# A change to a kernel

A Trainium2 kernel in Tile. Each change is traced through the code before it is run; then its result is given, and at the end why.

## The inputs

From the reference program:

~~~python
D_MODEL = 2048
BATCH = 1
SEQ = 256
DEPTH = 1
MIX_WIDTH = D_MODEL
ATTN_WIDTH = MIX_WIDTH // 2
CONV_WIDTH = MIX_WIDTH - ATTN_WIDTH
DIFF_HEAD_DIM = 64
DIFF_V_DIM = 2 * DIFF_HEAD_DIM
N_DIFF_HEADS = ATTN_WIDTH // DIFF_V_DIM
IN_COLS = 3 * ATTN_WIDTH + 2 * CONV_WIDTH
CONV_KERNEL = 31
D_FF = 5632
ROPE_THETA = 10000.0
Q_BLOCK = 128
RMS_EPS = 1e-6
LN_EPS = 1e-5
FFN_RESIDUAL_WEIGHT = 0.5
N_MOD = 9
POS_OFFSET_MAX = 1024
kernel_name = 'hybrid_diffattn_conformer_macaron_block'
_drawn_inputs = setup_inputs
def setup_inputs(seed: int = 0) -> dict:
    key = jax.random.key(seed)
    ks = jax.random.split(key, 32)
    f32 = jnp.float32
    D, F, L = D_MODEL, D_FF, DEPTH
    def nrm(k, shape, s):
        return jax.random.normal(k, shape, f32) * s
    gate_offset = jnp.repeat(jnp.tile(jnp.array([0.0, 0.0, 1.0], f32), 3), D)
    positions = (jnp.arange(SEQ, dtype=jnp.int32)[None, :]
                 + jax.random.randint(ks[2], (BATCH, 1), 0, POS_OFFSET_MAX, dtype=jnp.int32))
    return {
        'x': nrm(ks[0], (BATCH, SEQ, D), 1.0),
        'c': nrm(ks[1], (BATCH, D), 1.0),
        'positions': positions,
        'w_ada': nrm(ks[3], (L, D, N_MOD * D), 0.1 * D ** -0.5),
        'b_ada': nrm(ks[4], (L, N_MOD * D), 0.02) + gate_offset,
        'ffn1_norm': 1.0 + nrm(ks[5], (L, D), 0.02),
        'ffn1_w_gu': nrm(ks[6], (L, D, 2 * F), D ** -0.5),
        'ffn1_w_down': nrm(ks[7], (L, F, D), F ** -0.5),
        'mix_norm': 1.0 + nrm(ks[8], (L, D), 0.02),
        'w_in': nrm(ks[9], (L, D, IN_COLS), D ** -0.5),
        'q_norm': 1.0 + nrm(ks[10], (L, DIFF_HEAD_DIM), 0.02),
        'k_norm': 1.0 + nrm(ks[11], (L, DIFF_HEAD_DIM), 0.02),
        'lambda_q1': nrm(ks[12], (L, DIFF_HEAD_DIM), 0.1),
        'lambda_k1': nrm(ks[13], (L, DIFF_HEAD_DIM), 0.1),
        'lambda_q2': nrm(ks[14], (L, DIFF_HEAD_DIM), 0.1),
        'lambda_k2': nrm(ks[15], (L, DIFF_HEAD_DIM), 0.1),
        'subln': 1.0 + nrm(ks[16], (L, DIFF_V_DIM), 0.02),
        'conv_w': nrm(ks[17], (L, CONV_KERNEL, CONV_WIDTH), CONV_KERNEL ** -0.5),
        'conv_b': nrm(ks[18], (L, CONV_WIDTH), 0.02),
        'conv_ln_g': 1.0 + nrm(ks[19], (L, CONV_WIDTH), 0.02),
        'conv_ln_b': nrm(ks[20], (L, CONV_WIDTH), 0.02),
        'w_out': nrm(ks[21], (L, MIX_WIDTH, D), MIX_WIDTH ** -0.5),
        'ffn2_norm': 1.0 + nrm(ks[22], (L, D), 0.02),
        'ffn2_w_gu': nrm(ks[23], (L, D, 2 * F), D ** -0.5),
        'ffn2_w_down': nrm(ks[24], (L, F, D), F ** -0.5),
    }
def setup_inputs(seed=0):
    import zlib
    import numpy as np
    out = dict(_drawn_inputs(seed))
    spreads = {}
    factors = {'ffn1_norm': 5.569,
     'mix_norm': 3.45,
     'q_norm': 6.116,
     'k_norm': 6.576,
     'lambda_q2': 200.0,
     'subln': 155.055,
     'conv_b': 14.206,
     'conv_ln_g': 179.092,
     'conv_ln_b': 186.564,
     'ffn2_norm': 29.802,
     'lambda_q1': 3.284}
    for name, (base, spread) in spreads.items():
        noise = np.random.default_rng([zlib.crc32(name.encode()), seed]).standard_normal(out[name].shape)
        drawn = base * np.exp(spread * noise) if base else spread * noise
        out[name] = __import__('jax').numpy.asarray(drawn.astype(out[name].dtype))
    for name, factor in factors.items():
        out[name] = (out[name] * factor).astype(out[name].dtype)
    return out
~~~

## The kernel

This version passes the check below. Parts that the changes do not touch are left out, as marked.

~~~python
from collections import deque
from contextlib import ExitStack, nullcontext
import numpy as np
import concourse.bass as bass
import concourse.tile as tile
from concourse import mybir
from concourse._compat import with_exitstack
F32 = mybir.dt.float32
F32R = mybir.dt.float32r
BF16 = mybir.dt.bfloat16
I32 = mybir.dt.int32
AF = mybir.ActivationFunctionType
ALU = mybir.AluOpType
AX = mybir.AxisListType
P = 128
D = 2048
S = 256
NT = 2
KT = 16
F = 5632
NCH = 22
NFT = 44
H = 8
DH = 64
CK = 31
UNITS = 3
ADA_OUT = 0.8
PRE = 3
DVE_COLS = 4
AHEAD = 3
EXT = (1,) * 8 + (2,) * 4 + (3,) * 3
LOADS = [(0,), (1,), (2, 3), (4, 5), (6, 7)] + [(c,) for c in range(8, NCH)]
FIRST_ADA = (0, 0, 1, 1, 1, 1, 1, 0, 1, 1, 1, 1)
AGAIN = [4, 5, 6]
EARLY = [[3, 8, 9], [4, 5, 6], [7, 10, 11], [12, 13, 14]]
EARLY_3 = [13, 14]
TAPS = 7
RMS_EPS = 1e-6
LN_EPS = 1e-5
LAM_INIT = 0.8 - 0.6 * float(np.exp(-0.3 * 0))
NEG = -1e30
_COLS = {}
def _cols():
    pos = 0
    for name, n in (("c", KT), ("bada", 144), ("ident", P), ("n1", 16), ("nm", 16), ("n2", 16), ("convw", 8 * CK),
                    ("convb", 8), ("lng", 8), ("lnb", 8), ("subln", 1), ("qn", DH), ("kn", DH), ("lam", 4 * DH),
                    ("inv", 32), ("mask", P)):
        _COLS[name] = (pos, n)
        pos += n
    return pos
NCOLS = _cols()
@with_exitstack
def block_kernel(ctx: ExitStack, tc: tile.TileContext, x_in, pos_in, w_ada, small, w_gu1, w_dn1,
                 w_in, w_out, w_gu2, w_dn2, out):
    nc = tc.nc
    const = ctx.enter_context(tc.tile_pool(name="const", bufs=1))
    blkp = ctx.enter_context(tc.tile_pool(name="blkp", bufs=28))
    rawp = ctx.enter_context(tc.tile_pool(name="rawp", bufs=4))
    whp = ctx.enter_context(tc.tile_pool(name="whp", bufs=4))
    wlp = ctx.enter_context(tc.tile_pool(name="wlp", bufs=4))
    tmpp = ctx.enter_context(tc.tile_pool(name="tmpp", bufs=6))
    smp = ctx.enter_context(tc.tile_pool(name="smp", bufs=8))
    dramp = ctx.enter_context(tc.tile_pool(name="dramp", bufs=1, space=bass.MemoryType.DRAM))
    accp = ctx.enter_context(tc.tile_pool(name="accp", bufs=6, space=bass.MemoryType.PSUM))
    tpp = ctx.enter_context(tc.tile_pool(name="tpp", bufs=2, space=bass.MemoryType.PSUM))
    uid = [0]
    def nm(s):
        uid[0] += 1
        return f"{s}_{uid[0]}"
    def blk(shape, dtype=F32):
        return blkp.tile(shape, dtype, tag="blk", name=nm("blk"))
    def tmp(shape, dtype=F32):
        return tmpp.tile(shape, dtype, tag="tmp", name=nm("tmp"))
    def sm(shape, tag="sm"):
        return smp.tile(shape, F32, tag=tag, name=nm(tag))
    def acc_tile(shape=(P, 512)):
        return accp.tile(list(shape), F32, tag="acc", name=nm("acc"))
    def tp_tile(shape=(P, 512)):
        return tpp.tile(list(shape), F32, tag="tp", name=nm("tp"))
    cst = const.tile([P, NCOLS], F32, name="cst")
    pos_i = const.tile([P, NT], I32, name="pos_i")
    xall = const.tile([P, NT, D], F32, name="xall")
# ... lines 83 to 87 left out
    def col(name):
        p0, n = _COLS[name]
        return cst[:, p0:p0 + n]
    ident = col("ident")
    c_col = const.tile([P, KT], F32, name="c_col")
    identb = const.tile([P, P], BF16, name="identb")
    maskb = const.tile([P, P], BF16, name="maskb")
    half = const.tile([P, 8], F32, name="half")
    nc.gpsimd.memset(half, -0.5)
    nc.scalar.activation(out=c_col, in_=col("c"), func=AF.Silu)
    c_bc = const.tile([P, D], F32, name="c_bc")
    for i in range(4):
        pc = acc_tile()
# ... lines 101 to 103 left out
        nc.scalar.copy(out=c_bc[:, i * 512:(i + 1) * 512], in_=pc)
    def rstd_of(ss, n, count, eps):
        nc.vector.tensor_scalar(out=ss, in0=ss, scalar1=1.0 / count, scalar2=eps, op0=ALU.mult, op1=ALU.add)
        nc.gpsimd.tensor_tensor(out=ss, in0=ss, in1=half[:, :n], op=ALU.pow)
    bg = deque()
    def fill(n):
        while n > 0 and bg:
            bg.popleft()()
            n -= 1
    def drain():
        while bg:
            bg.popleft()()
    ada_cols = {}
    def ada(j):
        g = j // 8
        if g not in ada_cols:
            ada_cols[g] = const.tile([P, 8], F32, name=f"ada{g}")
        raw = rawp.tile([P, D], F32, tag="raw", name=nm("raw"))
        nc.sync.dma_start(out=raw, in_=w_ada[j])
        nc.vector.tensor_tensor_reduce(out=raw, in0=raw, in1=c_bc, scale=1.0, scalar=0.0, op0=ALU.mult,
                                       op1=ALU.add, accum_out=ada_cols[g][:, j % 8:j % 8 + 1])
        if j % 2 == 1:
            p0, o = _COLS["bada"][0] + j - 1, j % 8 - 1
            nc.vector.tensor_add(out=ada_cols[g][:, o:o + 2], in0=ada_cols[g][:, o:o + 2], in1=cst[:, p0:p0 + 2])
    ada_next = [2]
    credit = [0.0]
    def ada_until(j):
        while ada_next[0] < j:
            ada(ada_next[0])
            ada_next[0] += 1
    def ada_share(r, limit):
        credit[0] += r
        while credit[0] >= 1.0:
            credit[0] -= 1.0
            if ada_next[0] < limit:
                ada(ada_next[0])
                ada_next[0] += 1
    mods = {}
    scales = const.tile([P, 3 * KT], F32, name="scales")
    def modulation(base, k, norm):
        if (base, k) not in mods:
            j = base + 2 * k
            ada_until(j + 2)
            a = ada_cols[j // 8]
            G = scales[:, base // 3 + k:base // 3 + k + 1]
            nc.vector.scalar_tensor_tensor(out=G, in0=a[:, j % 8:j % 8 + 1], scalar=1.0, in1=col(norm)[:, k:k + 1],
                                           op0=ALU.add, op1=ALU.mult)
            mods[base, k] = (G, a[:, j % 8 + 1:j % 8 + 2])
        return mods[base, k]
    def first_modulation(between):
        ada_cols[0] = const.tile([P, 8], F32, name="ada0")
        p0 = _COLS["bada"][0]
        a = sm([P, 4], "adah")
        for i in range(2):
# ... lines 158 to 164 left out
            nc.vector.scalar_tensor_tensor(out=ada_cols[0][:, i:i + 1], in0=a[:, 2 * i:2 * i + 1],
                                           scalar=cst[:, p0 + i:p0 + i + 1], in1=a[:, 2 * i + 1:2 * i + 2],
                                           op0=ALU.add, op1=ALU.add)
            if i == 0:
                nc.vector.scalar_tensor_tensor(out=scales[:, 0:1], in0=ada_cols[0][:, 0:1], scalar=1.0,
                                               in1=col("n1")[:, 0:1], op0=ALU.add, op1=ALU.mult)
        mods[0, 0] = (scales[:, 0:1], ada_cols[0][:, 1:2])
    def gate(base, scale):
        ada_until(base + 16)
        g = sm([P, KT], "gate")
        for i in range(2):
            nc.vector.tensor_scalar(out=g[:, 8 * i:8 * i + 8], in0=ada_cols[base // 8 + i], scalar1=scale,
                                    scalar2=None, op0=ALU.mult)
        tp = tp_tile()
        nc.tensor.transpose(tp[:KT, :P], g, ident)
        row = tmp([KT, P])
        nc.scalar.copy(out=row, in_=tp[:KT, :P])
        line = dramp.tile([KT, P], F32, name=nm("gate_line"))
        nc.sync.dma_start(out=line, in_=row)
        res = []
        for pr in range(2):
            b = blk([P, 2, 512])
            src = line[8 * pr:8 * pr + 8, :].rearrange("k p -> (k p)").partition_broadcast(P)
            nc.sync.dma_start(out=b.rearrange("p a b -> p (a b)"), in_=src)
            res += [b[:, 0, :], b[:, 1, :]]
        return res
    w_dma = [None]
    def w_tile(src, held=False, ks=(0, 4), small_raw=False):
        k0, n = ks[0], ks[1] - ks[0]
        src = src.rearrange("p (k n) -> p k n", k=4)
        if not small_raw:
            raw = rawp.tile([P, 4, 512], F32, tag="raw", name=nm("raw"))
            w_dma[0] = nc.sync.dma_start(out=raw[:, :n, :], in_=src[:, k0:k0 + n, :])
        views = {}
        for h in range(0, n, 2):
            m = min(2, n - h)
            if small_raw:
                part = blk([P, 2, 512])
                w_dma[0] = nc.sync.dma_start(out=part[:, :m, :], in_=src[:, k0 + h:k0 + h + m, :])
                rw = part[:, :m, :]
            else:
                rw = raw[:, h:h + m, :]
            hi = blk([P, 2, 512], F32R) if held else whp.tile([P, 2, 512], F32R, tag="whi", name=nm("whi"))
            nc.scalar.copy(out=hi[:, :m, :], in_=rw)
            lo = blk([P, 2, 512], F32R) if held else wlp.tile([P, 2, 512], F32R, tag="wlo", name=nm("wlo"))
            nc.vector.tensor_sub(out=lo[:, :m, :], in0=rw, in1=hi[:, :m, :].bitcast(F32))
            for j in range(m):
                views[k0 + h + j] = (hi[:, j, :], lo[:, j, :])
        return lambda j: views[j]
    def w_first(cs):
        n = len(cs)
        raw = blk([P, 2, 512])
        w_dma[0] = nc.sync.dma_start(out=raw[:, :n, :], in_=w_gu1[cs[0]:cs[0] + n, 0].rearrange("c p n -> p c n")[:, :, :512])
        hi = whp.tile([P, 2, 512], F32R, tag="whi", name=nm("whi"))
        lo = wlp.tile([P, 2, 512], F32R, tag="wlo", name=nm("wlo"))
        nc.scalar.copy(out=hi[:, :n, :], in_=raw[:, :n, :])
        nc.vector.tensor_sub(out=lo[:, :n, :], in0=raw[:, :n, :], in1=hi[:, :n, :].bitcast(F32))
        return [lambda j, i=i: (hi[:, i, :], lo[:, i, :]) for i in range(n)]
    def mm3(acc, a, w, start, stop):
        ah, al = a
        wh, wl = w
        nc.tensor.matmul(acc, ah, wh, start=start, stop=False)
        nc.tensor.matmul(acc, ah, wl, start=False, stop=False)
        nc.tensor.matmul(acc, al, wh, start=False, stop=stop)
    def mm_tile(accs, w, act, k0, start, stop, ts=(0, 1), ks=(0, 4)):
        for j in range(*ks):
            for t in ts:
                mm3(accs[t], act(k0 + j, t), w(j), start and j == ks[0], stop and j == ks[1] - 1)
    def split_from_psum(tp, hi, lo):
        nc.scalar.copy(out=hi, in_=tp)
        nc.vector.tensor_sub(out=lo, in0=tp, in1=hi.bitcast(F32))
    def square_sum(n, t, dst, vec=False):
        q = tmp([P, 512])
        if vec:
            nc.vector.tensor_tensor_reduce(out=q, in0=x[n][:, t, :], in1=x[n][:, t, :], scale=1.0, scalar=0.0,
                                           op0=ALU.mult, op1=ALU.add, accum_out=dst[:, t, n:n + 1])
            return
        nc.scalar.activation(out=q, in_=x[n][:, t, :], func=AF.Square, accum_out=dst[:, t, n:n + 1])
    class Norm:
        def __init__(self, base, norm, ss_, dve_cols=2):
            self.base, self.norm, self.ss, self.dve_cols = base, norm, ss_, dve_cols
            self.r = [None] * NT
            self.hh, self.hl = [None] * 4, [None] * 4
            self.done = set()
        def rstd(self, t):
            r = sm([P, 1], "rstd")
            nc.vector.tensor_reduce(out=r, in_=self.ss[:, t, :], axis=AX.X, op=ALU.add)
            rstd_of(r, 1, D, RMS_EPS)
            self.r[t] = r
        def begin(self, kb, t, vec):
            if self.r[t] is None:
                self.rstd(t)
            if self.hh[kb] is None:
                self.hh[kb], self.hl[kb] = blk([P, 4, S], F32R), blk([P, 4, S], F32R)
            xn = tmp([P, 512])
            if vec:
                nc.vector.tensor_scalar(out=xn, in0=x[kb][:, t, :], scalar1=self.r[t], scalar2=None, op0=ALU.mult)
            else:
                nc.scalar.activation(out=xn, in_=x[kb][:, t, :], func=AF.Identity, scale=self.r[t])
            tp = tp_tile((P, 4, P))
            for j in range(4):
                nc.tensor.transpose(tp[:, j, :], xn[:, j * P:(j + 1) * P], ident)
            return tp, tmp([P, 4, P])
        def tile(self, src, hf, dst):
            k, ts = dst
            G, SH = modulation(self.base, k, self.norm)
            hi = self.hh[k // 4][:, k % 4, ts]
            nc.scalar.activation(out=hi, in_=src, func=AF.Identity, scale=G, bias=SH)
            nc.vector.tensor_scalar(out=hf, in0=src, scalar1=G, scalar2=SH, op0=ALU.mult, op1=ALU.add)
            self.last = nc.vector.tensor_sub(out=self.hl[k // 4][:, k % 4, ts], in0=hf, in1=hi.bitcast(F32))
        def begin_both(self):
            self.hh[0], self.hl[0] = blk([P, 4, S], F32R), blk([P, 4, S], F32R)
            tps = [tp_tile((P, 2, S)) for _ in range(2)]
            for t in range(NT):
                self.done.add((0, t))
                self.rstd(t)
                xn = tmp([P, 512])
                nc.scalar.activation(out=xn, in_=x[0][:, t, :], func=AF.Identity, scale=self.r[t])
                for j in range(4):
                    nc.tensor.transpose(tps[j // 2][:, j % 2, t * P:(t + 1) * P], xn[:, j * P:(j + 1) * P], ident)
            return [tps[j // 2][:, j % 2, :] for j in range(4)]
        def piece(self, kb, t, fine=False):
            if (kb, t) in self.done:
                return
            self.done.add((kb, t))
            tp, hf = self.begin(kb, t, fine)
            if fine:
                for j in range(4):
                    self.tile(tp[:, j, :], hf[:, j, :], (4 * kb + j, slice(t * P, (t + 1) * P)))
                return
            hi = self.hh[kb][:, :, t * P:(t + 1) * P]
            lo = self.hl[kb][:, :, t * P:(t + 1) * P]
            for j in range(4):
                G, SH = modulation(self.base, 4 * kb + j, self.norm)
                if j < self.dve_cols:
                    nc.vector.tensor_scalar(out=hf[:, j, :], in0=tp[:, j, :], scalar1=G, scalar2=SH, op0=ALU.mult,
                                            op1=ALU.add)
                else:
                    nc.scalar.activation(out=hf[:, j, :], in_=tp[:, j, :], func=AF.Identity, scale=G, bias=SH)
            nc.scalar.copy(out=hi, in_=hf)
            nc.vector.tensor_sub(out=lo, in0=hf, in1=hi.bitcast(F32))
        def act(self, k, t):
            sl_ = (slice(None), k % 4, slice(t * P, (t + 1) * P))
            return self.hh[k // 4][sl_], self.hl[k // 4][sl_]
    HOLD = 3
    HOLD_DN = 2
    def ffn(st, w_gu, w_dn, gate_base, ada_a, ada_b, nxt, again, early, early_3):
# ... lines 312 to 314 left out
        last_part = [None]
        def stage_a(c, w, accs, ts, n=4):
            mm_tile(accs, w, act, 0, True, True, ts, (0, n))
            if parts[c] is None:
                parts[c] = blk([P, NT, 512])
            for t in ts:
                last_part[0] = nc.scalar.copy(out=parts[c][:, t, :], in_=accs[t])
        def pieces(after=None):
            for kb in range(1, 4 if after and not any(e < 4 for e in ext) else 3):
                if ada_next[0] >= base + 8 * kb + 8:
                    with tc.issue_after(after.ins) if after else nullcontext():
                        for t in range(NT):
                            st.piece(kb, t)
        ext = [4] * NCH
        if not st.done:
            raws, begun = st.begin_both(), [0]
            ws = {}
            def load(i):
                cs = LOADS[i]
                if ext[cs[0]] == 1:
                    ws.update(zip(cs, w_first(cs)))
                else:
                    ws[cs[0]] = w_tile(w_gu[cs[0], 0], False, (0, ext[cs[0]]), ext[cs[0]] < 4)
            for c in range(NCH):
                ext[c] = EXT[c] if c < len(EXT) else 4
            def begin_ready():
                while begun[0] < 4 and base + 2 * begun[0] + 2 <= ada_next[0]:
                    st.tile(raws[begun[0]], tmp([P, S]), (begun[0], slice(0, S)))
                    begun[0] += 1
# ... lines 344 to 373 left out
        def segments(c, first, last):
            left = [(0, (ext[c], 4))] if first == 0 and ext[c] < 4 else []
            return left + [(pc, (0, 4)) for pc in range(max(first, 1), last)]
        def add_part(c, accs):
            for t in range(NT):
                nc.vector.tensor_add(out=parts[c][:, t, :], in0=accs[t], in1=parts[c][:, t, :])
# ... lines 380 to 412 left out
        def finish(c, accs):
            p = parts[c]
            tp = tp_tile((P, 2, S))
            for t in range(NT):
                nc.vector.tensor_add(out=p[:, t, :], in0=accs[t], in1=p[:, t, :])
                nc.scalar.activation(out=p[:, t, :256], in_=p[:, t, :256], func=AF.Silu)
                nc.vector.tensor_mul(out=p[:, t, 256:], in0=p[:, t, :256], in1=p[:, t, 256:])
                for i in range(2):
                    nc.tensor.transpose(tp[:, i, t * P:(t + 1) * P], p[:, t, 256 + i * P:256 + (i + 1) * P], ident)
            a = blk([P, 2, 2, S], F32R)
            split_from_psum(tp, a[:, 0], a[:, 1])
            aT[c] = a
# ... lines 425 to 445 left out
        def a_act(k, t):
            a = aT[k // 2]
            return a[:, 0, k % 2, t * P:(t + 1) * P], a[:, 1, k % 2, t * P:(t + 1) * P]
        gbc = None
        def evac(n, accs, ts=(0, 1)):
            for t in ts:
                m = tmp([P, 512])
                nc.vector.tensor_mul(out=m, in0=accs[t], in1=gbc[n])
                nc.vector.tensor_add(out=x[n][:, t, :], in0=x[n][:, t, :], in1=m)
                if nxt is None:
                    nc.sync.dma_start(out=out[t * P:(t + 1) * P, n * 512:(n + 1) * 512], in_=x[n][:, t, :])
                else:
                    square_sum(n, t, nxt.ss)
# ... lines 459 to 491 left out
    nlam = const.tile([P, 1], F32, name="nlam")
    sl = const.tile([P, 1], F32, name="sl")
    lsum = const.tile([P, 2], F32, name="lsum")
    def attention_constants():
        nc.vector.tensor_copy(out=identb, in_=ident)
        nc.vector.tensor_copy(out=maskb, in_=col("mask"))
        pos_f = const.tile([P, NT], F32, name="pos_f")
        nc.vector.tensor_copy(out=pos_f, in_=pos_i)
        ang = const.tile([P, NT, 32], F32, name="ang")
# ... lines 501 to 505 left out
        pieces, rest = [], two_pi
# ... lines 507 to 526 left out
        for name, sc in (("qn", 0.125), ("kn", 1.0)):
            g = col(name)
            gc = const.tile([P, NT, DH], F32, name=f"gc_{name}")
            gs = const.tile([P, NT, DH], F32, name=f"gs_{name}")
# ... lines 531 to 555 left out
    upad = [None] * 4
    ytile = [blk([P, 4, S]) for _ in range(2)]
    def conv_tap(cc, i, j):
        ct = 2 * cc + i
        y = ytile[ct // 4][:, ct % 4, :]
        p0 = _COLS["convw"][0] + ct * CK + j
        w = cst[:, p0:p0 + 1]
        u = upad[cc][:, i, j:j + S]
        if j == 0:
            b0 = _COLS["convb"][0] + ct
            nc.scalar.activation(out=y, in_=u, func=AF.Identity, scale=w, bias=cst[:, b0:b0 + 1])
        else:
            nc.vector.scalar_tensor_tensor(out=y, in0=u, scalar=w, in1=y, op0=ALU.mult, op1=ALU.add)
    def conv_chunk(cc, accs):
        tp = tp_tile((P, 2, S))
        for t in range(NT):
            sg = tmp([P, 256])
            nc.scalar.activation(out=sg, in_=accs[t][:, 256:], func=AF.Sigmoid)
            u = tmp([P, 256])
            nc.vector.tensor_mul(out=u, in0=accs[t][:, :256], in1=sg)
            for i in range(2):
                nc.tensor.transpose(tp[:, i, t * P:(t + 1) * P], u[:, i * P:(i + 1) * P], ident)
        ub = blk([P, 2, S + CK - 1])
        nc.gpsimd.memset(ub[:, :, :CK - 1], 0.0)
        nc.scalar.copy(out=ub[:, :, CK - 1:], in_=tp)
        upad[cc] = ub
        for j in range(CK):
            for i in range(2):
                bg.append(lambda i=i, j=j: conv_tap(cc, i, j))
    qT, kz, vv, rq_of = {}, {}, {}, {}
    def qk_chunk(name, g, accs):
        gc, gs = gcs["qn" if name == "q" else "kn"]
        if name == "q":
            dst = blk([P, 4, S])
            qT[g] = dst
        else:
            dst = [blk([P, 4, S]) for _ in range(2)]
            nc.gpsimd.memset(dst[0][DH:, :, :], 0.0)
            nc.gpsimd.memset(dst[1][:DH, :, :], 0.0)
            kz[g] = dst
        for t in range(NT):
            a3 = accs[t].rearrange("p (h d) -> p h d", d=DH)
            sq = tmp([P, 8, DH])
            rs = sm([P, 8], "rs8")
            for i in range(8):
                nc.scalar.activation(out=sq[:, i, :], in_=a3[:, i, :], func=AF.Square, accum_out=rs[:, i:i + 1])
            rstd_of(rs, 8, DH, RMS_EPS)
            if name == "q":
                rq_of[g, t] = rs
            A = tmp([P, 8, DH])
            nc.vector.tensor_mul(out=A, in0=a3, in1=gc[:, t, :].unsqueeze(1).to_broadcast([P, 8, DH]))
            B = tmp([P, 8, DH])
            for h2 in range(2):
                o = slice(32 * h2, 32 * h2 + 32)
                r = slice(32 - 32 * h2, 64 - 32 * h2)
                nc.vector.tensor_mul(out=B[:, :, o], in0=a3[:, :, r],
                                     in1=gs[:, t, o].unsqueeze(1).to_broadcast([P, 8, 32]))
            nc.vector.tensor_add(out=A, in0=A, in1=B)
            if name == "k":
                for i in range(8):
                    nc.scalar.activation(out=A[:, i, :], in_=A[:, i, :], func=AF.Identity, scale=rs[:, i:i + 1])
            tp = tp_tile((P, 4, P))
            Af = A.rearrange("p h d -> p (h d)")
            for i in range(4):
                nc.tensor.transpose(tp[:, i, :], Af[:, i * P:(i + 1) * P], ident)
            ts = slice(t * P, (t + 1) * P)
            if name == "q":
                nc.scalar.copy(out=dst[:, :, ts], in_=tp)
            else:
                nc.scalar.copy(out=dst[0][:DH, :, ts], in_=tp[:DH])
                nc.scalar.copy(out=dst[1][DH:, :, ts], in_=tp[DH:])
    def v_chunk(g, accs):
        v = blk([P, NT, 512])
        for t in range(NT):
            nc.scalar.copy(out=v[:, t, :], in_=accs[t])
        vv[g] = v
    mh, ml = [None] * 4, [None] * 4
    avs = {}
    aTs_of = {}
    def attn_probs(g, qb, hh_):
        nk = qb + 1
        sc = acc_tile((P, 2, S))
        for m in range(2):
            for kb in range(nk):
                o = sc[:, m, kb * P:(kb + 1) * P]
                nc.tensor.matmul(o, qT[g][:, hh_, qb * P:(qb + 1) * P], kz[g][m][:, hh_, kb * P:(kb + 1) * P],
                                 start=True, stop=kb != qb)
                if kb == qb:
                    nc.tensor.matmul(o, identb, maskb, start=False, stop=True)
        nmax = sm([P, 2], "nmax")
        nc.vector.tensor_reduce(out=nmax, in_=sc[:, :, :nk * P], axis=AX.X, op=ALU.max, negate=True)
        rq = rq_of[g, qb][:, 2 * hh_:2 * hh_ + 2]
        nc.vector.tensor_mul(out=nmax, in0=nmax, in1=rq)
        pr = tmp([P, 2, S])
        sums = sm([P, 2], "sums")
        for m in range(2):
            nc.scalar.activation(out=pr[:, m, :nk * P], in_=sc[:, m, :nk * P], func=AF.Exp, bias=nmax[:, m:m + 1],
                                 scale=rq[:, m:m + 1], accum_out=sums[:, m:m + 1])
        nc.vector.reciprocal(out=sums, in_=sums)
        nc.vector.tensor_mul(out=sums[:, 1:2], in0=sums[:, 1:2], in1=nlam)
        nc.scalar.activation(out=pr[:, 1, :nk * P], in_=pr[:, 1, :nk * P], func=AF.Identity, scale=sums[:, 1:2])
        nc.vector.scalar_tensor_tensor(out=pr[:, 0, :nk * P], in0=pr[:, 0, :nk * P], scalar=sums[:, 0:1],
                                       in1=pr[:, 1, :nk * P], op0=ALU.mult, op1=ALU.add)
        tp = tp_tile((P, 2, P))
        for kb in range(nk):
            nc.tensor.transpose(tp[:, kb, :], pr[:, 0, kb * P:(kb + 1) * P], ident)
        if hh_ == 0:
            aTs_of[g, qb] = blk([P, 4, 2, P])
        nc.scalar.copy(out=aTs_of[g, qb][:, hh_, :nk, :], in_=tp[:, :nk, :])
    def attn_av(g, qb, hh_):
        nk = qb + 1
        aTs = aTs_of[g, qb][:, hh_]
        if hh_ == 0:
            avs[(g, qb)] = acc_tile((P, 4, P))
        av = avs[(g, qb)]
        for kb in range(nk):
            nc.tensor.matmul(av[:, hh_, :], aTs[:, kb, :], vv[g][:, kb, hh_ * P:(hh_ + 1) * P],
                             start=kb == 0, stop=kb == nk - 1)
        if hh_ == 3:
            sq = tmp([P, 4, P])
            rs = sm([P, 4], "rs4")
            for i in range(4):
                nc.scalar.activation(out=sq[:, i, :], in_=av[:, i, :], func=AF.Square, accum_out=rs[:, i:i + 1])
            rstd_of(rs, 4, 2 * DH, RMS_EPS)
            on = tmp([P, 4, P])
            for i in range(4):
                nc.scalar.activation(out=on[:, i, :], in_=av[:, i, :], func=AF.Identity, scale=rs[:, i:i + 1])
            tp2 = tp_tile((P, 4, P))
            for i in range(4):
                nc.tensor.transpose(tp2[:, i, :], on[:, i, :], ident)
            if mh[g] is None:
                mh[g], ml[g] = blk([P, 4, S], F32R), blk([P, 4, S], F32R)
            ts = slice(qb * P, (qb + 1) * P)
            hi = mh[g][:, :, ts]
            nc.scalar.activation(out=hi, in_=tp2, func=AF.Identity, scale=sl)
            nc.vector.scalar_tensor_tensor(out=ml[g][:, :, ts], in0=tp2, scalar=sl, in1=hi.bitcast(F32),
                                           op0=ALU.mult, op1=ALU.subtract)
    def conv_ln():
        ones = tmp([P, 1])
        nc.gpsimd.memset(ones, 1.0 / 1024.0)
        def channel_mean(src):
            m = tp_tile((P, NT))
            for t in range(NT):
                for ct in range(8):
                    nc.tensor.matmul(m[:, t:t + 1], src[ct // 4][:, ct % 4, t * P:(t + 1) * P], ones,
                                     start=ct == 0, stop=ct == 7)
            return m
        def spread(v):
            r = tp_tile((P, S))
            for t in range(NT):
                nc.tensor.transpose(r[:, t * P:(t + 1) * P], v[:, t:t + 1].to_broadcast([P, P]), ident)
            return r
        mv = sm([P, NT], "rv")
        nc.vector.tensor_copy(out=mv, in_=channel_mean(ytile))
        mean = spread(mv)
        sqs = []
        for b in range(2):
            nc.vector.tensor_sub(out=ytile[b], in0=ytile[b], in1=mean.unsqueeze(1).to_broadcast([P, 4, S]))
            q = blk([P, 4, S])
            nc.scalar.activation(out=q, in_=ytile[b], func=AF.Square)
            sqs.append(q)
        rv = sm([P, NT], "rv")
        nc.vector.tensor_scalar(out=rv, in0=channel_mean(sqs), scalar1=LN_EPS, scalar2=None, op0=ALU.add)
        nc.gpsimd.tensor_tensor(out=rv, in0=rv, in1=half[:, :NT], op=ALU.pow)
        rs = spread(rv)
        for b in range(2):
            nc.vector.tensor_mul(out=ytile[b], in0=ytile[b], in1=rs.unsqueeze(1).to_broadcast([P, 4, S]))
            g0, b0 = _COLS["lng"][0] + 4 * b, _COLS["lnb"][0] + 4 * b
            for i in range(4):
                nc.scalar.activation(out=ytile[b][:, i, :], in_=ytile[b][:, i, :], func=AF.Silu,
                                     scale=cst[:, g0 + i:g0 + i + 1], bias=cst[:, b0 + i:b0 + i + 1])
            mh[2 + b], ml[2 + b] = blk([P, 4, S], F32R), blk([P, 4, S], F32R)
            nc.scalar.copy(out=mh[2 + b], in_=ytile[b])
            nc.vector.tensor_sub(out=ml[2 + b], in0=ytile[b], in1=mh[2 + b].bitcast(F32))
    kinds = [("q", 0), ("k", 0), ("q", 1), ("k", 1), ("v", 0), ("v", 1)]
    probs, avq = deque(), deque()
    def finish_mix(ci, accs):
        if ci < 4:
            conv_chunk(ci, accs)
            return
        kind, g = kinds[ci - 4]
        if kind == "v":
            v_chunk(g, accs)
            avq.extend((g, qb, h_) for qb in range(2) for h_ in range(4))
        else:
            qk_chunk(kind, g, accs)
            if kind == "k":
                if g == 0:
                    nc.scalar.activation(out=lsum, in_=lsum, func=AF.Exp)
                    nc.vector.tensor_sub(out=nlam, in0=lsum[:, 1:2], in1=lsum[:, 0:1])
                    nc.vector.tensor_scalar(out=nlam, in0=nlam, scalar1=-LAM_INIT, scalar2=None, op0=ALU.add)
                probs.extend((g, qb, h_) for qb in range(2) for h_ in range(4))
    pend = []
    first = [(c, w_tile(w_in[c, 0], c > 0), [acc_tile() for _ in range(NT)]) for c in range(HOLD)]
    for t in range(NT):
        for c, w, accs in first:
            mm_tile(accs, w, act, 0, True, False, (t,))
    for ci in range(10):
        p0 = 1 if ci < HOLD else 0
        accs = first[ci][2] if ci < HOLD else [acc_tile() for _ in range(NT)]
        for pc in range(p0, 4):
            for t in range(NT):
# ... lines 758 to 760 left out
            if pc == p0:
                while pend:
                    finish_mix(*pend.pop(0))
            fill(TAPS)
            for _ in range(UNITS):
                if probs:
                    attn_probs(*probs.popleft())
                if avq:
                    attn_av(*avq.popleft())
        pend.append((ci, accs))
    while pend:
        finish_mix(*pend.pop(0))
    while probs:
        attn_probs(*probs.popleft())
    drain()
    while avq:
        attn_av(*avq.popleft())
    conv_ln()
    gbc = gate(80, 1.0)
    def m_act(k, t):
        return mh[k // 4][:, k % 4, t * P:(t + 1) * P], ml[k // 4][:, k % 4, t * P:(t + 1) * P]
    def evac_out(n, accs, ts=(0, 1)):
        for t in ts:
            m = tmp([P, 512])
            nc.vector.tensor_mul(out=m, in0=accs[t], in1=gbc[n])
            nc.vector.tensor_add(out=x[n][:, t, :], in0=x[n][:, t, :], in1=m)
            square_sum(n, t, norm2.ss)
    accs = {}
    def out_tile(n, pc, start, stop, held=False):
        w = w_tile(w_out[n, pc], held)
        if start:
            accs[n] = [acc_tile() for _ in range(NT)]
        if held:
            return w
        mm_tile(accs[n], w, m_act, 4 * pc, start, stop)
        ada_share(ADA_OUT, 112)
    for pc in range(4):
        for n in range(3):
            out_tile(n, pc, pc == 0, pc == 3)
    held = []
    out_tile(3, 0, True, False)
    for pc in range(1, 4):
        held.append((pc, out_tile(3, pc, False, False, True)))
    for n in range(3):
        evac_out(n, accs[n])
    ada_until(104)
    for t in range(NT):
        for pc, w in held:
# ... lines 809 to 812 left out
def _f(a):
    return np.ascontiguousarray(a)
def _layout(inputs):
    g = {k: np.asarray(v) for k, v in inputs.items()}
    def cols(v, n):
        return v.reshape(n, P).T
# ... lines 819 to 826 left out
    def rep(v):
        return np.broadcast_to(v.reshape(1, -1), (P, v.size))
# ... lines 829 to 840 left out
    def tiles(w, cols_list):
        k = w.shape[0]
        w4 = w.reshape(k // 512, 4, P, -1)
        res = np.empty((len(cols_list), k // 512, P, 4, 512), w.dtype)
        for i, cl in enumerate(cols_list):
            o = 0
            for a, b in cl:
                res[i, :, :, :, o:o + b - a] = w4[..., a:b].transpose(0, 2, 1, 3)
                o += b - a
        return res.reshape(len(cols_list), k // 512, P, 2048)
# ... lines 851 to 862 left out
def kernel(**inputs):
# ... lines 864 to 867 left out
    for name, a in _layout(inputs).items():
        arrays[f"in_{name}_dram"] = a
        args.append(nc.dram_tensor(f"in_{name}_dram", a.shape, mybir.dt.from_np(a.dtype), kind="ExternalInput").ap())
    o = nc.dram_tensor("out_0_dram", (S, D), F32, kind="ExternalOutput").ap()
# ... lines 872 to 876 left out
~~~

## The check

Each version is built for the chip and then run in the instruction-level simulator with its race detector on. The run must end, and the outputs must be finite and agree with the reference within bounds. A version can fail by a data race, a semaphore race, a deadlock, NaN or inf, wrong values, a read of memory that it has not written, or a refusal by the build. The simulator fills memory that was never written with NaN and refuses most reads of bytes that still belong to an earlier tile. Tile gives a tile its slot at its first write; tiles of one tag take their slots in the order in which the code first writes them, while other ready work may be reordered; a deadlock over slots is found when the kernel is built.

## Change 1, to the kernel above

~~~diff
--- before.py
+++ after.py
@@ -34,6 +34,7 @@
 AGAIN = [4, 5, 6]
 EARLY = [[3, 8, 9], [4, 5, 6], [7, 10, 11], [12, 13, 14]]
 EARLY_3 = [13, 14]
+ORDER = [(0, 0), (1, 0), (0, 1), (1, 1), (2, 0), (2, 1)] + [(n, pc) for pc in (2, 3) for n in range(3)]
 TAPS = 7
 RMS_EPS = 1e-6
 LN_EPS = 1e-5
@@ -113,6 +114,17 @@
     def drain():
         while bg:
             bg.popleft()()
+    later = []
+    def after_tiles(n, fn):
+        later.append([n, fn])
+    def tick():
+        for e in later:
+            e[0] -= 1
+        while later and later[0][0] <= 0:
+            later.pop(0)[1]()
+    def flush():
+        while later:
+            later.pop(0)[1]()
     ada_cols = {}
     def ada(j):
         g = j // 8
@@ -175,18 +187,20 @@
         for i in range(2):
             nc.vector.tensor_scalar(out=g[:, 8 * i:8 * i + 8], in0=ada_cols[base // 8 + i], scalar1=scale,
                                     scalar2=None, op0=ALU.mult)
-        tp = tp_tile()
-        nc.tensor.transpose(tp[:KT, :P], g, ident)
-        row = tmp([KT, P])
-        nc.scalar.copy(out=row, in_=tp[:KT, :P])
-        line = dramp.tile([KT, P], F32, name=nm("gate_line"))
-        nc.sync.dma_start(out=line, in_=row)
         res = []
-        for pr in range(2):
-            b = blk([P, 2, 512])
-            src = line[8 * pr:8 * pr + 8, :].rearrange("k p -> (k p)").partition_broadcast(P)
-            nc.sync.dma_start(out=b.rearrange("p a b -> p (a b)"), in_=src)
-            res += [b[:, 0, :], b[:, 1, :]]
+        def rest():
+            tp = tp_tile()
+            nc.tensor.transpose(tp[:KT, :P], g, ident)
+            row = tmp([KT, P])
+            nc.scalar.copy(out=row, in_=tp[:KT, :P])
+            line = dramp.tile([KT, P], F32, name=nm("gate_line"))
+            nc.sync.dma_start(out=line, in_=row)
+            for pr in range(2):
+                b = blk([P, 2, 512])
+                src = line[8 * pr:8 * pr + 8, :].rearrange("k p -> (k p)").partition_broadcast(P)
+                nc.sync.dma_start(out=b.rearrange("p a b -> p (a b)"), in_=src)
+                res.extend((b[:, 0, :], b[:, 1, :]))
+        after_tiles(1, rest)
         return res
     w_dma = [None]
     def w_tile(src, held=False, ks=(0, 4), small_raw=False):
@@ -230,6 +244,7 @@
         for j in range(*ks):
             for t in ts:
                 mm3(accs[t], act(k0 + j, t), w(j), start and j == ks[0], stop and j == ks[1] - 1)
+        tick()
     def split_from_psum(tp, hi, lo):
         nc.scalar.copy(out=hi, in_=tp)
         nc.vector.tensor_sub(out=lo, in0=tp, in1=hi.bitcast(F32))
@@ -246,6 +261,7 @@
             self.r = [None] * NT
             self.hh, self.hl = [None] * 4, [None] * 4
             self.done = set()
+            self.open = {}
         def rstd(self, t):
             r = sm([P, 1], "rstd")
             nc.vector.tensor_reduce(out=r, in_=self.ss[:, t, :], axis=AX.X, op=ALU.add)
@@ -261,6 +277,8 @@
                 nc.vector.tensor_scalar(out=xn, in0=x[kb][:, t, :], scalar1=self.r[t], scalar2=None, op0=ALU.mult)
             else:
                 nc.scalar.activation(out=xn, in_=x[kb][:, t, :], func=AF.Identity, scale=self.r[t])
+            return xn
+        def transposed(self, xn):
             tp = tp_tile((P, 4, P))
             for j in range(4):
                 nc.tensor.transpose(tp[:, j, :], xn[:, j * P:(j + 1) * P], ident)
@@ -287,11 +305,18 @@
             if (kb, t) in self.done:
                 return
             self.done.add((kb, t))
-            tp, hf = self.begin(kb, t, fine)
+            xn = self.begin(kb, t, fine)
             if fine:
+                tp, hf = self.transposed(xn)
                 for j in range(4):
                     self.tile(tp[:, j, :], hf[:, j, :], (4 * kb + j, slice(t * P, (t + 1) * P)))
                 return
+            self.open[kb, t] = xn
+            after_tiles(1, lambda: self.complete(kb, t))
+        def complete(self, kb, t):
+            if (kb, t) not in self.open:
+                return
+            tp, hf = self.transposed(self.open.pop((kb, t)))
             hi = self.hh[kb][:, :, t * P:(t + 1) * P]
             lo = self.hl[kb][:, :, t * P:(t + 1) * P]
             for j in range(4):
@@ -304,6 +329,7 @@
             nc.scalar.copy(out=hi, in_=hf)
             nc.vector.tensor_sub(out=lo, in0=hf, in1=hi.bitcast(F32))
         def act(self, k, t):
+            self.complete(k // 4, t)
             sl_ = (slice(None), k % 4, slice(t * P, (t + 1) * P))
             return self.hh[k // 4][sl_], self.hl[k // 4][sl_]
     HOLD = 3
@@ -567,21 +593,26 @@
         else:
             nc.vector.scalar_tensor_tensor(out=y, in0=u, scalar=w, in1=y, op0=ALU.mult, op1=ALU.add)
     def conv_chunk(cc, accs):
-        tp = tp_tile((P, 2, S))
+        us = []
         for t in range(NT):
             sg = tmp([P, 256])
             nc.scalar.activation(out=sg, in_=accs[t][:, 256:], func=AF.Sigmoid)
             u = tmp([P, 256])
             nc.vector.tensor_mul(out=u, in0=accs[t][:, :256], in1=sg)
-            for i in range(2):
-                nc.tensor.transpose(tp[:, i, t * P:(t + 1) * P], u[:, i * P:(i + 1) * P], ident)
-        ub = blk([P, 2, S + CK - 1])
-        nc.gpsimd.memset(ub[:, :, :CK - 1], 0.0)
-        nc.scalar.copy(out=ub[:, :, CK - 1:], in_=tp)
-        upad[cc] = ub
-        for j in range(CK):
-            for i in range(2):
-                bg.append(lambda i=i, j=j: conv_tap(cc, i, j))
+            us.append(u)
+        def rest():
+            tp = tp_tile((P, 2, S))
+            for t in range(NT):
+                for i in range(2):
+                    nc.tensor.transpose(tp[:, i, t * P:(t + 1) * P], us[t][:, i * P:(i + 1) * P], ident)
+            ub = blk([P, 2, S + CK - 1])
+            nc.gpsimd.memset(ub[:, :, :CK - 1], 0.0)
+            nc.scalar.copy(out=ub[:, :, CK - 1:], in_=tp)
+            upad[cc] = ub
+            for j in range(CK):
+                for i in range(2):
+                    bg.append(lambda i=i, j=j: conv_tap(cc, i, j))
+        after_tiles(1, rest)
     qT, kz, vv, rq_of = {}, {}, {}, {}
     def qk_chunk(name, g, accs):
         gc, gs = gcs["qn" if name == "q" else "kn"]
@@ -593,6 +624,17 @@
             nc.gpsimd.memset(dst[0][DH:, :, :], 0.0)
             nc.gpsimd.memset(dst[1][:DH, :, :], 0.0)
             kz[g] = dst
+        def transposed(t, A):
+            tp = tp_tile((P, 4, P))
+            Af = A.rearrange("p h d -> p (h d)")
+            for i in range(4):
+                nc.tensor.transpose(tp[:, i, :], Af[:, i * P:(i + 1) * P], ident)
+            ts = slice(t * P, (t + 1) * P)
+            if name == "q":
+                nc.scalar.copy(out=dst[:, :, ts], in_=tp)
+            else:
+                nc.scalar.copy(out=dst[0][:DH, :, ts], in_=tp[:DH])
+                nc.scalar.copy(out=dst[1][DH:, :, ts], in_=tp[DH:])
         for t in range(NT):
             a3 = accs[t].rearrange("p (h d) -> p h d", d=DH)
             sq = tmp([P, 8, DH])
@@ -614,22 +656,14 @@
             if name == "k":
                 for i in range(8):
                     nc.scalar.activation(out=A[:, i, :], in_=A[:, i, :], func=AF.Identity, scale=rs[:, i:i + 1])
-            tp = tp_tile((P, 4, P))
-            Af = A.rearrange("p h d -> p (h d)")
-            for i in range(4):
-                nc.tensor.transpose(tp[:, i, :], Af[:, i * P:(i + 1) * P], ident)
-            ts = slice(t * P, (t + 1) * P)
-            if name == "q":
-                nc.scalar.copy(out=dst[:, :, ts], in_=tp)
-            else:
-                nc.scalar.copy(out=dst[0][:DH, :, ts], in_=tp[:DH])
-                nc.scalar.copy(out=dst[1][DH:, :, ts], in_=tp[DH:])
+            after_tiles(1, lambda t=t, A=A: transposed(t, A))
     def v_chunk(g, accs):
         v = blk([P, NT, 512])
         for t in range(NT):
             nc.scalar.copy(out=v[:, t, :], in_=accs[t])
         vv[g] = v
     mh, ml = [None] * 4, [None] * 4
+    m_parts = [0] * 4
     avs = {}
     aTs_of = {}
     def attn_probs(g, qb, hh_):
@@ -656,12 +690,14 @@
         nc.scalar.activation(out=pr[:, 1, :nk * P], in_=pr[:, 1, :nk * P], func=AF.Identity, scale=sums[:, 1:2])
         nc.vector.scalar_tensor_tensor(out=pr[:, 0, :nk * P], in0=pr[:, 0, :nk * P], scalar=sums[:, 0:1],
                                        in1=pr[:, 1, :nk * P], op0=ALU.mult, op1=ALU.add)
-        tp = tp_tile((P, 2, P))
-        for kb in range(nk):
-            nc.tensor.transpose(tp[:, kb, :], pr[:, 0, kb * P:(kb + 1) * P], ident)
-        if hh_ == 0:
-            aTs_of[g, qb] = blk([P, 4, 2, P])
-        nc.scalar.copy(out=aTs_of[g, qb][:, hh_, :nk, :], in_=tp[:, :nk, :])
+        def rest():
+            tp = tp_tile((P, 2, P))
+            for kb in range(nk):
+                nc.tensor.transpose(tp[:, kb, :], pr[:, 0, kb * P:(kb + 1) * P], ident)
+            if hh_ == 0:
+                aTs_of[g, qb] = blk([P, 4, 2, P])
+            nc.scalar.copy(out=aTs_of[g, qb][:, hh_, :nk, :], in_=tp[:, :nk, :])
+        after_tiles(1, rest)
     def attn_av(g, qb, hh_):
         nk = qb + 1
         aTs = aTs_of[g, qb][:, hh_]
@@ -680,16 +716,19 @@
             on = tmp([P, 4, P])
             for i in range(4):
                 nc.scalar.activation(out=on[:, i, :], in_=av[:, i, :], func=AF.Identity, scale=rs[:, i:i + 1])
-            tp2 = tp_tile((P, 4, P))
-            for i in range(4):
-                nc.tensor.transpose(tp2[:, i, :], on[:, i, :], ident)
-            if mh[g] is None:
-                mh[g], ml[g] = blk([P, 4, S], F32R), blk([P, 4, S], F32R)
-            ts = slice(qb * P, (qb + 1) * P)
-            hi = mh[g][:, :, ts]
-            nc.scalar.activation(out=hi, in_=tp2, func=AF.Identity, scale=sl)
-            nc.vector.scalar_tensor_tensor(out=ml[g][:, :, ts], in0=tp2, scalar=sl, in1=hi.bitcast(F32),
-                                           op0=ALU.mult, op1=ALU.subtract)
+            def rest():
+                tp2 = tp_tile((P, 4, P))
+                for i in range(4):
+                    nc.tensor.transpose(tp2[:, i, :], on[:, i, :], ident)
+                if mh[g] is None:
+                    mh[g], ml[g] = blk([P, 4, S], F32R), blk([P, 4, S], F32R)
+                ts = slice(qb * P, (qb + 1) * P)
+                hi = mh[g][:, :, ts]
+                nc.scalar.activation(out=hi, in_=tp2, func=AF.Identity, scale=sl)
+                nc.vector.scalar_tensor_tensor(out=ml[g][:, :, ts], in0=tp2, scalar=sl, in1=hi.bitcast(F32),
+                                               op0=ALU.mult, op1=ALU.subtract)
+                m_parts[g] += 1
+            after_tiles(1, rest)
     def conv_ln():
         ones = tmp([P, 1])
         nc.gpsimd.memset(ones, 1.0 / 1024.0)
@@ -705,28 +744,37 @@
             for t in range(NT):
                 nc.tensor.transpose(r[:, t * P:(t + 1) * P], v[:, t:t + 1].to_broadcast([P, P]), ident)
             return r
-        mv = sm([P, NT], "rv")
-        nc.vector.tensor_copy(out=mv, in_=channel_mean(ytile))
-        mean = spread(mv)
-        sqs = []
-        for b in range(2):
-            nc.vector.tensor_sub(out=ytile[b], in0=ytile[b], in1=mean.unsqueeze(1).to_broadcast([P, 4, S]))
-            q = blk([P, 4, S])
-            nc.scalar.activation(out=q, in_=ytile[b], func=AF.Square)
-            sqs.append(q)
-        rv = sm([P, NT], "rv")
-        nc.vector.tensor_scalar(out=rv, in0=channel_mean(sqs), scalar1=LN_EPS, scalar2=None, op0=ALU.add)
-        nc.gpsimd.tensor_tensor(out=rv, in0=rv, in1=half[:, :NT], op=ALU.pow)
-        rs = spread(rv)
-        for b in range(2):
-            nc.vector.tensor_mul(out=ytile[b], in0=ytile[b], in1=rs.unsqueeze(1).to_broadcast([P, 4, S]))
-            g0, b0 = _COLS["lng"][0] + 4 * b, _COLS["lnb"][0] + 4 * b
-            for i in range(4):
-                nc.scalar.activation(out=ytile[b][:, i, :], in_=ytile[b][:, i, :], func=AF.Silu,
-                                     scale=cst[:, g0 + i:g0 + i + 1], bias=cst[:, b0 + i:b0 + i + 1])
-            mh[2 + b], ml[2 + b] = blk([P, 4, S], F32R), blk([P, 4, S], F32R)
-            nc.scalar.copy(out=mh[2 + b], in_=ytile[b])
-            nc.vector.tensor_sub(out=ml[2 + b], in0=ytile[b], in1=mh[2 + b].bitcast(F32))
+        def stage1():
+            mv = sm([P, NT], "rv")
+            nc.vector.tensor_copy(out=mv, in_=channel_mean(ytile))
+            after_tiles(1, lambda: stage2(mv))
+        def stage2(mv):
+            mean = spread(mv)
+            sqs = []
+            for b in range(2):
+                nc.vector.tensor_sub(out=ytile[b], in0=ytile[b], in1=mean.unsqueeze(1).to_broadcast([P, 4, S]))
+                q = blk([P, 4, S])
+                nc.scalar.activation(out=q, in_=ytile[b], func=AF.Square)
+                sqs.append(q)
+            after_tiles(1, lambda: stage3(sqs))
+        def stage3(sqs):
+            rv = sm([P, NT], "rv")
+            nc.vector.tensor_scalar(out=rv, in0=channel_mean(sqs), scalar1=LN_EPS, scalar2=None, op0=ALU.add)
+            nc.gpsimd.tensor_tensor(out=rv, in0=rv, in1=half[:, :NT], op=ALU.pow)
+            after_tiles(1, lambda: stage4(rv))
+        def stage4(rv):
+            rs = spread(rv)
+            for b in range(2):
+                nc.vector.tensor_mul(out=ytile[b], in0=ytile[b], in1=rs.unsqueeze(1).to_broadcast([P, 4, S]))
+                g0, b0 = _COLS["lng"][0] + 4 * b, _COLS["lnb"][0] + 4 * b
+                for i in range(4):
+                    nc.scalar.activation(out=ytile[b][:, i, :], in_=ytile[b][:, i, :], func=AF.Silu,
+                                         scale=cst[:, g0 + i:g0 + i + 1], bias=cst[:, b0 + i:b0 + i + 1])
+                mh[2 + b], ml[2 + b] = blk([P, 4, S], F32R), blk([P, 4, S], F32R)
+                nc.scalar.copy(out=mh[2 + b], in_=ytile[b])
+                nc.vector.tensor_sub(out=ml[2 + b], in0=ytile[b], in1=mh[2 + b].bitcast(F32))
+                m_parts[2 + b] = NT
+        stage1()
     kinds = [("q", 0), ("k", 0), ("q", 1), ("k", 1), ("v", 0), ("v", 1)]
     probs, avq = deque(), deque()
     def finish_mix(ci, accs):
@@ -770,13 +818,12 @@
         pend.append((ci, accs))
     while pend:
         finish_mix(*pend.pop(0))
-    while probs:
-        attn_probs(*probs.popleft())
-    drain()
-    while avq:
-        attn_av(*avq.popleft())
-    conv_ln()
-    gbc = gate(80, 1.0)
+    def attention_step(n):
+        for _ in range(n):
+            if probs:
+                attn_probs(*probs.popleft())
+            elif avq:
+                attn_av(*avq.popleft())
     def m_act(k, t):
         return mh[k // 4][:, k % 4, t * P:(t + 1) * P], ml[k // 4][:, k % 4, t * P:(t + 1) * P]
     def evac_out(n, accs, ts=(0, 1)):
@@ -794,9 +841,18 @@
             return w
         mm_tile(accs[n], w, m_act, 4 * pc, start, stop)
         ada_share(ADA_OUT, 112)
-    for pc in range(4):
-        for n in range(3):
-            out_tile(n, pc, pc == 0, pc == 3)
+    gbc = None
+    for i, (n, pc) in enumerate(ORDER):
+        if i == 0:
+            drain()
+            attention_step(len(probs) + len(avq))
+        if i == 1:
+            conv_ln()
+            gbc = gate(80, 1.0)
+        while m_parts[pc] < NT:
+            later.pop(0)[1]()
+        out_tile(n, pc, pc == 0, pc == 3)
+    flush()
     held = []
     out_tile(3, 0, True, False)
     for pc in range(1, 4):
~~~

### Trace

1. The hunks, in order.
- `ORDER`: twelve (n, pc) pairs: pc 0 and 1 for n = 0..2 first, then pc 2 and 3.
- `later`, `after_tiles`, `tick`, `flush`: a queue of deferred emissions.
- `gate`: the transpose ("tp"), `row` ("tmp"), DRAM line and two "blk" broadcasts are deferred; `res` is returned empty.
- `mm_tile`: calls `tick()` after its matmuls.
- `Norm`: `begin` returns `xn` ("tmp"); `complete` is deferred, and `act` forces it.
- `conv_chunk`: transposes, `ub`, `upad` and the `bg.append` calls are deferred; the `us` tiles ("tmp") stay live.
- `qk_chunk`: transposes of `A` ("tmp") into `qT`/`kz` are deferred.
- `m_parts`; `attn_probs` and `attn_av` defer their transposes; `pr` and `on` ("tmp") stay live.
- `conv_ln`: four chained stages.
- Tail: attention, `conv_ln` and `gate(80)` move into the `ORDER` loop.

2. Firing rule. An entry queued with n = 1 is emitted after all matmuls of the next `mm_tile`. Lines 758 to 760 are left out. They are the body of `for t in range(NT)` and come before `if pc == p0`. The printed part of each pc trip emits `finish_mix`, `fill` and the `UNITS` loop with no `tick` among them. Whatever `finish_mix` defers is therefore emitted no earlier than the next pc trip.

3. When does K of group 0 finish? `kinds[ci - 4]` gives ci 4 = q0, 5 = k0, 6 = q1, 7 = k1, 8 = v0, 9 = v1. Chunk ci is finished at the first pc of chunk ci + 1. So at ci = 6, pc = 0, `finish_mix(5, accs)` runs `qk_chunk("k", 0, ...)`. It emits the two memsets, sets `kz[0]`, and queues `transposed` for t = 0 and 1. Then `probs.extend` adds eight units. In the same trip `for _ in range(UNITS)` pops (0,0,0), (0,0,1) and (0,0,2).

4. Who writes `kz[0]` before `attn_probs(0, 0, 0)` reads it? The read is `kz[g][m][:, hh_, kb * P:(kb + 1) * P]`: all 128 partitions, head 0, columns 0..127. The memsets cover `dst[0][DH:]` and `dst[1][:DH]` only. The other halves come from `nc.scalar.copy(out=dst[0][:DH, :, ts], in_=tp[:DH])` and its twin, which are still in `later`. Nothing in `attn_probs` forces them, unlike `Norm.act`. The matmul is traced before its producer, so the copy is ordered after the read. Partitions 0..63 of `dst[0]` hold an earlier "blk" tile's bytes at that point. If the program ever ran, this would be a refused read. The same happens for g = 1 at ci = 8.

5. Do the six "tmp" slots suffice at that point? First writes of the tag follow code order, and a slot is freed only when every reader has run. The writes at ci = 6, pc = 0 are:
- t = 0: `sq0`, `A0`, `B0`. `sq0` frees after its Squares and `B0` after `tensor_add`. `A0` is read by the deferred transposes.
- t = 1: `sq1`, `A1`, `B1`, with the same lifetimes.
- `pr` for heads 0, 1, 2, each read by a deferred transpose.

That holds A0, A1, pr0, pr1, pr2: five of six. Their TensorE readers follow the next matmuls, and "tmp" alone closes with one slot spare. At pc = 1 three new `pr` replace three released ones.

6. Do the six "acc" banks suffice in the same trip? Chunk 6 holds two banks. Chunk 5's two free once `qk_chunk` has read them on ScalarE and VectorE. Each `sc` is released after its Exp, which needs its `pr` slot and a "sums" slot. No cycle arises here.

7. ci = 7, pc = 0 runs `qk_chunk("q", 1)`, holding A0 and A1, then the last two units of group 0: four held. ci = 8, pc = 0 repeats step 5 for group 1 with five held. ci = 9, pc = 0 runs `v_chunk(0)` and then interleaves two `attn_probs(1, 1, ·)` with `attn_av(0, 0, 0..2)`. At pc = 1, (0,0,3) writes `sq` and `on`, and (0,1,0), (0,1,1) follow. At pc = 2, (0,1,2) and (0,1,3) finish. At most three "tmp" tiles are held, and `aTs_of[0, ·]` was set two chunks earlier, so no key is missing.

8. Group 1 in the tail. Its probs ran 3, 3 in ci = 8 at pc 0 and 1, and 2 at pc 2. This corrects step 7: `probs` drains within ci = 8, and group 0's last two units ran at ci = 6, pc = 2, so none remain for ci = 7 or ci = 9. Their `rest` calls fire by ci = 8, pc = 3. After the loop `finish_mix(9)` queues eight av units. At i = 0 `attention_step(8)` emits them, holding two `on` tiles. `avs[1,0]` and `avs[1,1]` take two banks, released after the Identity reads. `m_parts[0]` is already 2, since both rests fired by ci = 9, pc = 3.

9. The `ORDER` loop.
- i = 0: the tick fires both group-1 rests, so `m_parts[1] = 2`.
- i = 1: `conv_ln` writes `ones`, runs stage1 and queues stage2; the gate's rest is queued behind it. Both fire at this tick. Stage3 is appended with count 1 and waits.
- i = 2 fires stage3 and i = 3 fires stage4, which sets `m_parts[2]` and `m_parts[3]`.
- i = 6 (pc 2) finds them set, so the `while` never pops an empty list.
- `start` comes at pc 0 and `stop` at pc 3 for each n.
- Banks: n = 0, 1, 2 take six, with no `av` alive by i = 4. In "tp", `m` frees after its copy, and `mean` frees before `rs` is needed.
- `gbc` is filled before `evac_out`.

10. `conv_chunk`. The taps are now queued one trip later. The last chunk, cc = 3, finishes at ci = 4, pc = 0, and its rest fires at pc = 1, long before `drain()` at i = 0. `us` holds two "tmp" tiles. `upad[cc]` is set before its taps are queued, so the lookup succeeds.

11. `Norm` and the FFN gate. `act` calls `complete` before returning the slices. `open.pop` makes the queued second call return at once. In the printed `pieces`, up to three kb times two t give six `xn` tiles written with no tick between them. `complete` then needs a seventh "tmp" for `hf`. Is that a cycle? The transposes read `xn` before `hf` is written, so the first transposes release a slot. They need only a "tp" bank. The lines calling `pieces`, `gate` and `evac` in `ffn` (344 to 373, 380 to 412, 425 to 445, 459 to 491) are left out, so the counts there cannot be formed.

12. Weighing. The slot counts that can be formed close: five of six "tmp" at worst, six of six "acc" in the tail. A build-time slot cycle in the unseen FFN parts is possible but is not shown by any printed line. The read in step 4 is certain on every schedule. The scores matmul at ci = 6, pc = 0 reads halves of `kz[0]` whose copies are emitted afterwards, in "blk" slots whose bytes belonged to earlier tiles. The forecast is a refused read of unwritten or stale memory.

Verdict before the run: it reads memory that it has not written, or goes out of bounds (chance of passing: 3 in 100).

### Result

The version read memory that it had not written, or went out of bounds.

~~~text
RuntimeError: Attempt to read data for sbuf tensor blk_1272_7092 (id: 1118) accessed memory that's potentially conflicting with
  - blk_1092_5926 (line 72, id: 960)
~~~

## Trying a fix

Step 4 found it. The message fits: `blk_1272` is most likely a `kz[0]` half read before its deferred copy, and `blk_1092` the slot's earlier owner; line 72 is only `blk`. The repair must publish the `probs` units after the `transposed` entries, for both groups.

~~~diff
--- before.py
+++ after.py
@@ -793,5 +793,5 @@
                     nc.vector.tensor_sub(out=nlam, in0=lsum[:, 1:2], in1=lsum[:, 0:1])
                     nc.vector.tensor_scalar(out=nlam, in0=nlam, scalar1=-LAM_INIT, scalar2=None, op0=ALU.add)
-                probs.extend((g, qb, h_) for qb in range(2) for h_ in range(4))
+                after_tiles(1, lambda: probs.extend((g, qb, h_) for qb in range(2) for h_ in range(4)))
     pend = []
     first = [(c, w_tile(w_in[c, 0], c > 0), [acc_tile() for _ in range(NT)]) for c in range(HOLD)]
~~~

The entry stands behind both `transposed` entries, so `kz[g]` is complete before any unit is popped. Units run 3, 3, 2 at pc 1 to 3 of ci 6 and 8. Their last rests fire at pc 0 of ci 7 and 9, before `attn_av` needs them. `A0` and `A1` no longer overlap `pr`, so "tmp" pressure falls. "blk" tiles live one trip longer but end before the next chunk's tiles. A hidden FFN or tail fault remains the main risk. Chance of passing: 82 in 100.

The patched version passed the check.

The run confirms that the read is gone and that the delayed units bring no deadlock or wrong value; the patched version was not run on a chip. The patch cures the order and gives up the scores units in the trip that finishes K. The forecast's trip counts rest on left-out lines 758 to 760 ticking once a trip. `attn_av` still reads `aTs_of` without forcing its deferred copy; that is another place to guard.

## Why change 1 failed

The rule comes from the code and the message: a read traced before its writer is not made to wait for it, finds the slot's earlier contents, and is in most cases refused, as here. Before the change the copies were emitted inside `qk_chunk`, ahead of `probs.extend`. By the code a chip would be harmed too: the scores of three heads in each group, for the first query block, would be formed from stale bytes (not run).

The trace in hindsight. The forecast was right. Step 4 decided it, given step 3's timing. Step 7 was false on unit timing and step 8 corrected it: eight units at three a trip run 3, 3, 2. Step 7's "two chunks earlier" stayed uncorrected: `aTs_of[0, ·]` is set in ci = 6, three chunks before ci = 9. Steps 5, 8 and 10 rested on the left-out lines ticking in each pc trip; step 3 and the conclusion of step 2 need only printed lines. Step 2's claim that all three left-out lines are the body of the `t` loop is not shown. Step 11 left the FFN counts open; the run reached the simulator, so no build-time slot cycle exists. The trace named no second fault beyond the same read for g = 1, which the patched version also removes.

To carry over. When a producer's emission is moved into a deferred queue, find every place that releases its consumers, such as a work list extended straight after the call, and check that the release is deferred behind the producer or forces it first.
